# A change to a kernel

A Trainium2 kernel in raw Bass. Each change is traced through the code before it is run; then its result is given, and at the end why.

## The inputs

From the reference program:

~~~python
D_MODEL = 1024
BATCH = 1
SEQ = 128
DEPTH = 1
DEC_BATCH = 1
DEC_SEQ = 512
PAST_LEN = 256
GRID_W = 64
D_CONV = 512
CONV_K = 31
D_MLSTM = 512
N_HEADS = 4
HEAD_DIM = D_MLSTM // N_HEADS
CHUNK = 64
N_GROUPS = 4
EXPERTS_PER_GROUP = 4
N_EXPERTS = N_GROUPS * EXPERTS_PER_GROUP
TOP_K_IN_GROUP = 2
D_EXPERT = 256
N_ADA = 6
EPS = 1e-6
N_IN = 2 * D_CONV + 4 * D_MLSTM + 4 * N_HEADS + 2 * D_MODEL
kernel_name = 'hybrid_conv_mlstm_hmoe_diffusion_step'
_drawn_inputs = setup_inputs
def setup_inputs(seed: int = 0) -> dict:
    key = jax.random.key(seed)
    ks = jax.random.split(key, 32)
    nrm = lambda k, shape, s: jax.random.normal(k, shape, jnp.float32) * s
    D = D_MODEL
    f_bias = jnp.linspace(3.0, 6.0, N_HEADS, dtype=jnp.float32)
    gate_sel = jnp.array([0.0, 1.0], jnp.float32)[None, None, :, None]
    b_gates = nrm(ks[12], (DEPTH, 2, 2, N_HEADS), 0.1) + gate_sel * f_bias
    return {
        'x_prompt': nrm(ks[0], (BATCH, SEQ, D), 1.0),
        'x_sample': nrm(ks[1], (DEC_BATCH, DEC_SEQ, D), 1.0),
        'state_C': nrm(ks[2], (DEC_BATCH, DEPTH, 2, N_HEADS, HEAD_DIM, HEAD_DIM), 0.3),
        'state_n': nrm(ks[3], (DEC_BATCH, DEPTH, 2, N_HEADS, HEAD_DIM), 0.3),
        'state_m': nrm(ks[4], (DEC_BATCH, DEPTH, 2, N_HEADS), 0.5),
        'c': nrm(ks[5], (DEC_BATCH, D), 1.0),
        'c_ctx': nrm(ks[6], (D,), 1.0),
        'norm1_g': 1.0 + nrm(ks[7], (DEPTH, D), 0.05),
        'w_ada': nrm(ks[8], (DEPTH, D, N_ADA * D), 0.5 * D ** -0.5),
        'b_ada': nrm(ks[9], (DEPTH, N_ADA * D), 0.02),
        'w_in': nrm(ks[10], (DEPTH, D, N_IN), D ** -0.5),
        'b_in': nrm(ks[11], (DEPTH, N_IN), 0.02),
        'b_gates': b_gates,
        'w_dw': nrm(ks[13], (DEPTH, CONV_K, D_CONV), CONV_K ** -0.5),
        'b_dw': nrm(ks[14], (DEPTH, D_CONV), 0.02),
        'conv_ln_g': 1.0 + nrm(ks[15], (DEPTH, D_CONV), 0.05),
        'conv_ln_b': nrm(ks[16], (DEPTH, D_CONV), 0.02),
        'w_conv_out': nrm(ks[17], (DEPTH, D_CONV, D), D_CONV ** -0.5),
        'mlstm_hn_g': 1.0 + nrm(ks[18], (DEPTH, D_MLSTM), 0.05),
        'w_mlstm_out': nrm(ks[19], (DEPTH, D_MLSTM, D), D_MLSTM ** -0.5),
        'w_o': nrm(ks[20], (DEPTH, D, D), D ** -0.5),
        'norm2_g': 1.0 + nrm(ks[21], (DEPTH, D), 0.05),
        'w_rg': nrm(ks[22], (DEPTH, D, N_GROUPS), D ** -0.5),
        'b_rg': nrm(ks[23], (DEPTH, N_GROUPS), 0.01),
        'w_re': nrm(ks[24], (DEPTH, D, N_EXPERTS), D ** -0.5),
        'b_re': nrm(ks[25], (DEPTH, N_EXPERTS), 0.01),
        'w_e_gate': nrm(ks[26], (DEPTH, N_EXPERTS, D, D_EXPERT), D ** -0.5),
        'w_e_up': nrm(ks[27], (DEPTH, N_EXPERTS, D, D_EXPERT), D ** -0.5),
        'w_e_down': nrm(ks[28], (DEPTH, N_EXPERTS, D_EXPERT, D), D_EXPERT ** -0.5),
        'norm_final_g': 1.0 + nrm(ks[29], (D,), 0.05),
    }
def setup_inputs(seed=0):
    import zlib
    import numpy as np
    out = dict(_drawn_inputs(seed))
    spreads = {}
    factors = {'state_C': 8.0,
     'state_n': 8.0,
     'state_m': 8.0,
     'b_dw': 8.0,
     'conv_ln_g': 6.649,
     'conv_ln_b': 7.014,
     'mlstm_hn_g': 8.0,
     'norm2_g': 2.88,
     'b_rg': 8.0,
     'b_re': 7.197}
    for name, (base, spread) in spreads.items():
        noise = np.random.default_rng([zlib.crc32(name.encode()), seed]).standard_normal(out[name].shape)
        drawn = base * np.exp(spread * noise) if base else spread * noise
        out[name] = __import__('jax').numpy.asarray(drawn.astype(out[name].dtype))
    for name, factor in factors.items():
        out[name] = (out[name] * factor).astype(out[name].dtype)
    return out
~~~

## The kernel

This version passes the check below. Parts that the changes do not touch are left out, as marked.

~~~python
from contextlib import ExitStack
import concourse.bass as bass
from concourse import mybir
P = 128
D = 1024
KT = D // P
TP, TL = 128, 512
T = TP + TL
NT = T // P
HALF = T // 2
H, HD = 4, 128
DI = H * HD
# ... lines 13 to 20 left out
NE, GE, NG = 16, 4, 4
# ... lines 22 to 27 left out
NB = NE + OVER
NS = NB + NB % 2
LATE = 2
FILL_AT = NE - LATE
# ... lines 32 to 35 left out
FILL = (NS - FILL_AT) // 2
# ... lines 37 to 42 left out
ZERO_ROW = NS * CAP
# ... lines 44 to 46 left out
NGRP, GRP = 4, 32
# ... lines 48 to 57 left out
AX = mybir.AxisListType.X
MUL, ADD, SUB, MAX, MIN = ALU.mult, ALU.add, ALU.subtract, ALU.max, ALU.min
# ... lines 60 to 109 left out
TILES, TILES_OF = psum_tiles()
TILE_AT = {m: n for n, m in enumerate(TILES)}
# ... lines 112 to 126 left out
def build(nc, a, out):
# ... lines 128 to 136 left out
    y_d = nc.dram_tensor("y_d", [NS * CAP + 1, D], F32, kind="Internal").ap()
# ... lines 138 to 145 left out
    pick = keep("pick", [P, GRP])
# ... lines 147 to 234 left out
    iota = place("iota", R0 + 2 * K, [P, P])
# ... lines 236 to 238 left out
    slot_i = place("slot_i", R0 + 3 * K + 128, [P, NS], I32)
    expert_i = place("expert_i", R0 + 4 * K + 640, [P, NS], I32)
    pairs_i = place("pairs_i", R0 + 4 * K + 768, [P, 1], I32)
    h2t = place("h2t", 130 * K, [P, 2, KT, P])
    r1 = place("r1", 92 * K, [P, 20, NT * NE])
    oa = place("oa", 125 * K + 256, [P, 2, NT, P], BF16)
    ob = place("ob", CV0 + 5 * K + 512, [P, 2, NT, 2, NS], BF16)
    obh = place("obh", CV0 + 4 * K + 256, [P, 2, NT, NS])
    obw = place("obw", 128 * K, [P, 3, 2 * NT, NS], BF16)
    w3 = place("w3", CV0 + 7 * K, [P, 3, 2 * NT], BF16)
    wfrac = place("wfrac", CV0 + 7 * K + 64, [P, 2 * NT])
    wslot = place("wslot", CV0 + 7 * K + 128, [P, NS])
    orow = place("orow", 98 * K + 512, [P, NS - NE, NE])
    toff = place("toff", 99 * K + 704, [P, NT, NS])
    picks = place("picks", 99 * K + 512, [P, NT, NE], BF16)
# ... lines 254 to 273 left out
    g2row = place("g2row", 76 * K, [P, D])
# ... lines 275 to 287 left out
    plane = lambda n, w: r1[:, n, 0:NT * w].rearrange("p (t w) -> p t w", w=w)
    rexp = [plane(0, NG), plane(1, 1)]
    psum = top.enter_context(nc.psum_tensor("psum", [P, 8, 512], F32))
# ... lines 291 to 304 left out
    z_done = sem("z_done")
    z_free = sem("z_free")
    act_step = sem("act_step")
    dve_step = sem("dve_step")
# ... lines 309 to 344 left out
    h2_ss, h2_inv, h2_rstd, h2_dve, h2_pe, h2_ev, lg_done = (
        sem(n) for n in ("h2_ss", "h2_inv", "h2_rstd", "h2_dve", "h2_pe", "h2_ev", "lg_done"))
# ... lines 347 to 390 left out
    def ab_bank(n):
        return 2 * ((len(TILES) + n) % 2)
# ... lines 393 to 412 left out
    def chunk_used(eng, g):
        kind, i = UNITS[g]
        if kind == "mod":
            eng.wait_ge(z_done, i // 2 + 1)
        elif TILES_OF[g]:
            eng.wait_ge(z_done, TILES_OF[g][-1][0] + 1)
# ... lines 419 to 421 left out
            eng.wait_ge(wo_done, NT * (i // 2 + 1))
    def with_high(pe, dst, terms):
        for k, (lh, ll, rh) in enumerate(terms):
            pe.matmul(dst, lh, rh, start=(k == 0), stop=False)
            pe.matmul(dst, ll, rh, start=False, stop=False)
    def with_low(pe, dst, terms):
        for k, (lh, rl) in enumerate(terms):
            mm = pe.matmul(dst, lh, rl, start=False, stop=(k == len(terms) - 1))
        return mm
    def load_mod(eng, j, dst, landed):
        for v in range(2):
            eng.dma_start(dst[:, v, :], mod2_d[v:v + 1, j * D:(j + 1) * D].to_broadcast([P, D])).then_inc(landed, 16)
    LG_BANK = 2
    def logits_bank(t):
        return (4, 7)[t % 2]
    def h2_out(act, t, parts=range(2)):
        if t >= 2:
            act.wait_ge(lgt_pe, t - 1)
        for q in parts:
            act.wait_ge(h2_pe, 2 * t + q + 1)
            act.activation(h2t[:, t % 2, 4 * q:4 * q + 4, :],
                           psum[:, 5 + q, :].rearrange("p (k n) -> p k n", k=4), ACT.Copy).then_inc(h2_ev, 1)
    def logits_out(act, t):
        act.wait_ge(lgt_pe, t + 1)
        act.activation(lgt[:, t, :], psum[:, logits_bank(t), 0:P], ACT.Copy).then_inc(lgt_done, 1)
    def routing(dve, then):
        four = lambda n: r1[:, n, 0:80].rearrange("p (t g e) -> p t g e", t=NT, g=NG)
        full = lambda n: r1[:, n, 0:80].rearrange("p (t e) -> p t e", t=NT)
        col = lambda n: r1[:, n, 0:NT]
        over = lambda ap, w: ap.unsqueeze(2).to_broadcast([P, NT, w])
        desc = r1[:, 19, 0:NG]
        def first_max(src, top, hot, t1, t2):
            then(dve.tensor_reduce(top, src, AX, MAX))
            then(dve.tensor_tensor(t1, src, over(top, NG), ALU.is_ge))
            then(dve.tensor_tensor(t1, t1, desc.unsqueeze(1).to_broadcast([P, NT, NG]), MUL))
            then(dve.tensor_reduce(t2, t1, AX, MAX))
            then(dve.tensor_tensor(hot, t1, over(t2, NG), ALU.is_equal))
        gl, el = lg[:, :, 0:NG], lg[:, :, NG:20].rearrange("p t (g e) -> p t g e", g=NG)
        first_max(gl, col(2), plane(3, NG), plane(4, NG), col(5))
        then(dve.tensor_tensor(four(6), el, plane(3, NG).unsqueeze(3).to_broadcast([P, NT, NG, GE]), MUL))
        then(dve.tensor_reduce(plane(7, GE), four(6).rearrange("p t g e -> p t e g"), AX, ADD))
        first_max(plane(7, GE), col(8), plane(9, GE), plane(4, GE), col(5))
        then(dve.scalar_tensor_tensor(out=plane(10, GE), in0=plane(9, GE), scalar=NEG, in1=plane(7, GE), op0=MUL, op1=ADD))
        first_max(plane(10, GE), col(11), plane(12, GE), plane(4, GE), col(5))
        for n, hot in ((13, 9), (14, 12)):
            then(dve.tensor_tensor(four(n), plane(3, NG).unsqueeze(3).to_broadcast([P, NT, NG, GE]),
                                   plane(hot, GE).unsqueeze(2).to_broadcast([P, NT, NG, GE]), MUL))
        dve.tensor_tensor(picks[:, :, :], full(13), full(14), ADD).then_inc(picked, 1)
        dve.tensor_tensor(rexp[0], gl, over(col(2), NG), SUB).then_inc(rt_x, 1)
        dve.tensor_tensor(r1[:, 1, 0:NT], col(11), col(8), SUB).then_inc(rt_x, 1)
        dve.wait_ge(rt_x, 2)
        dve.wait_ge(rt_pe, 1)
        rf = r1[:, :, :].rearrange("p a b -> p (a b)")
        W = NT * NE
        pc, qc = rf[:, 6 * W:7 * W + NE], rf[:, 8 * W:9 * W + NE]
        tok = lambda ap: ap[:, 0:W].rearrange("p (t e) -> p t e", t=NT)
        pos, q, ov = tok(pc), tok(qc), qc[:, W:W + NE]
        incl, base, blk, place_in = r1[:, 10, 0:NE], r1[:, 10, NE:2 * NE], full(11), full(12)
        then(dve.tensor_copy(pc, psum[:, 5, 0:W + NE]))
        then(dve.tensor_scalar(pc[:, W:W + NE], pc[:, W:W + NE], -1.0, 0.0, ADD, MAX))
        then(dve.tensor_scalar(qc, pc, 1.0 / CAP, -(CAP - 1.0) / (2 * CAP), MUL, ADD))
        then(dve.tensor_scalar(qc, qc, ROUND, -ROUND, ADD, ADD))
        then(dve.tensor_tensor_scan(incl, ones[:, 0:NE], ov, 0.0, MUL, ADD))
        then(dve.tensor_tensor(base, incl, ov, SUB))
        then(dve.scalar_tensor_tensor(out=base, in0=base, scalar=float(NE - 1), in1=iota[:, 0:NE], op0=ADD, op1=SUB))
        wide = lambda ap: ap.unsqueeze(1).to_broadcast([P, NT, NE])
        then(dve.tensor_tensor(blk, q, wide(base), ADD))
        then(dve.scalar_tensor_tensor(out=blk, in0=q, scalar=0.0, in1=blk, op0=ALU.is_gt, op1=MUL))
        then(dve.tensor_tensor(blk, blk, wide(iota[:, 0:NE]), ADD))
        then(dve.scalar_tensor_tensor(out=place_in, in0=q, scalar=-float(CAP), in1=pos, op0=MUL, op1=ADD))
        then(dve.tensor_tensor(r1[:, 15:19, :].rearrange("p (w i) e -> p w i e", w=2),
                               r1[:, 13:15, :].unsqueeze(1).to_broadcast([P, 2, 2, NT * NE]),
                               r1[:, 11:13, :].unsqueeze(2).to_broadcast([P, 2, 2, NT * NE]), MUL))
        then(dve.tensor_reduce(r1[:, 2, 0:4 * NT].rearrange("p (a t) -> p a t", t=NT),
                          r1[:, 15:19, :].rearrange("p a (t e) -> p a t e", t=NT), AX, ADD))
        dve.tensor_tensor(obh[:, :, :, :].rearrange("p i t n -> p (i t) n"),
                          iota[:, 0:NS].unsqueeze(1).to_broadcast([P, 2 * NT, NS]),
                          r1[:, 2, 0:2 * NT].unsqueeze(2).to_broadcast([P, 2 * NT, NS]), ALU.is_equal).then_inc(picked, 1)
        dve.wait_ge(picked, 2)
        dve.tensor_tensor(oa[:, :, :, :].rearrange("p i t n -> p (i t) n"), iota[:, :].unsqueeze(1).to_broadcast([P, 2 * NT, P]),
# ... lines 502 to 507 stand in the diff
                                      op0=MUL, op1=ADD))
        dve.tensor_scalar(slot_i[:, :], r1[:, 17, 0:NS], float(EMPTY * P), None, ADD).then_inc(slots, 1)
    def slot_weights(dve, then):
        col = lambda n: r1[:, n, 0:NT]
        dve.wait_ge(rt_exp, 2)
        then(dve.tensor_reduce(col(7), rexp[0], AX, ADD))
        then(dve.reciprocal(col(7), col(7)))
        then(dve.tensor_scalar(col(8), r1[:, 1, 0:NT], 1.0, None, ADD))
        then(dve.reciprocal(col(8), col(8)))
        then(dve.tensor_tensor(wgt[:, 0, :], col(7), col(8), MUL))
        then(dve.tensor_tensor(wgt[:, 1, :], wgt[:, 0, :], r1[:, 1, 0:NT], MUL))
        both = wgt[:, :, :].rearrange("p i t -> p (i t)")
        then(dve.tensor_copy(w3[:, 0, :], both))
        then(dve.tensor_tensor(wfrac[:, :], both, w3[:, 0, :], SUB))
        then(dve.tensor_copy(w3[:, 1, :], wfrac[:, :]))
        then(dve.tensor_tensor(w3[:, 2, :], wfrac[:, :], w3[:, 1, :], SUB))
        hot = obh[:, :, :, :].rearrange("p i t n -> p (i t) n")
        for k in range(3):
            ins = dve.tensor_tensor(obw[:, k, :, :], hot, w3[:, k, :].unsqueeze(2).to_broadcast([P, 2 * NT, NS]), MUL)
        ins.then_inc(hots, 1)
    def late_weights(dve):
        dve.wait_ge(rt_pe, 3)
        dve.tensor_reduce(wslot[:, :], psum[:, 6, 4 * NS:7 * NS].rearrange("p (k n) -> p n k", k=3), AX, ADD).then_inc(tables, 1)
        dve.wait_ge(tables, 2)
    def late_tables(dve, then):
        pair_of = lambda n: r1[:, n, 0:2 * NT].rearrange("p (i t) -> p i t", i=2)
# ... lines 534 to 543 stand in the diff
        odds, pairs = r1[:, 18, 0:(OVER - 1) // 2], r1[:, 18, 8:9]
        then(dve.tensor_scalar(odds, iota[:, 1:OVER - 1:2], incl[:, NE - 1:NE], None, ALU.is_lt))
        then(dve.tensor_reduce(pairs, odds, AX, ADD))
        first_late, beyond = r1[:, 18, 9:10], pair_of(7)
        then(dve.tensor_scalar(first_late, pairs, 2.0 * CAP, float((NE + 1 - LATE) * CAP), MUL, ADD))
        then(dve.tensor_scalar(beyond, pair_of(6), first_late, None, ALU.is_ge))
        then(dve.scalar_tensor_tensor(out=beyond, in0=beyond, scalar=float(ZERO_ROW), in1=pair_of(6), op0=MUL, op1=MAX))
        dve.tensor_copy(row_i[:, :, :].rearrange("p t i -> p i t"), beyond)
        dve.tensor_copy(pairs_i[:, :], pairs).then_inc(tables, 1)
    def pair_count(eng):
        eng.wait_ge(tables, 2)
        return eng.value_load(pairs_i[0:1, 0:1], min_val=0, max_val=(OVER - 1) // 2) + NE // 2
    def buffer(b, s):
        return (0, 2, 1)[b % 3] if isinstance(b, int) and b < THREE_UNTIL else s
    def loads(b, s, u):
        return b // 3 + 1 if isinstance(b, int) and b < THREE_UNTIL else u + 1 - FEWER
    def raw_of(b, s, c):
        n = buffer(b, s)
        return third_raw[:, c, :] if n == 2 else w_raw[:, 2 * n + c, :]
    def low_of(b, s):
        n = buffer(b, s)
        return third_l[:, :, :] if n == 2 else w_l[:, 2 * n:2 * n + 2, :]
    def pair_slots(p):
        return (2 * p + 1, 1, p), (2 * p + 2, 0, p + 1)
    def experts_pool(pool):
        pool.wait_ge(picked, 2)
        pool.tensor_tensor(ob[:, :, :, 1, :], obh[:, :, :, :], toff[:, :, :].unsqueeze(1).to_broadcast([P, 2, NT, NS]),
                           MUL).then_inc(consts, 1)
        pool.wait_ge(h2_st, 16 * (NT + 1))
        pool.wait_ge(slots, 1)
        def carry(n, ap):
            pool.tensor_tensor(tick[:, n:n + 1], ap, ap, ADD)
        def gather(s, index):
            pool.indirect_dma_start(out=xg[:, s, :], out_offset=None, in_=h2_d,
                                    in_offset=bass.IndirectOffsetOnAxis(ap=index, axis=0),
                                    bounds_check=T - 1, oob_is_err=False).then_inc(xg_in[s], 16)
        def known_gather(b):
            if b >= 2:
                pool.wait_ge(xt_done, 2 * b - 2)
            gather(b % 2, slot_i[:, b:b + 1])
        def counted_gather(s, b):
            pool.wait_ge(xt_done, 2 * b - 2)
            carry(1, slot_i[:, 0:1])
            pool.tensor_copy(slot_b[:, s:s + 1], slot_i[:, bass.ds(b, 1)]).then_inc(slot_set, 1)
            pool.wait_ge(slot_set, b - (POOL_LOOP_AT + 2))
            carry(0, slot_b[:, s:s + 1])
            gather(s, slot_b[:, s:s + 1])
        def low(s, b):
            pool.wait_ge(d_hi, b + 1)
            n = buffer(b, s)
            pool.tensor_tensor(down_l[n][:, :], down_raw[n][:, :], down_h[:, s, :].bitcast(F32), SUB).then_inc(d_lo, 1)
        for b in range(3):
            known_gather(b)
        for b in range(POOL_LOOP_AT):
            known_gather(b + 3)
            low(b % 2, b)
        pairs = pair_count(pool)
        with pool.Fori(POOL_LOOP_AT // 2, pairs - 2) as p:
            for b, s, _ in pair_slots(p):
                counted_gather(1 - s, b + 3)
                low(s, b)
        counted_gather(0, 2 * pairs)
        low(1, 2 * pairs - 3)
        low(0, 2 * pairs - 2)
        low(1, 2 * pairs - 1)
        pool.wait_ge(y_st[0], 16 * (pairs + FILL))
        pool.wait_ge(y_st[1], 16 * (pairs - 1 + FILL))
        pool.wait_ge(xt_done, 4 * pairs + 2)
        carry(2, row_i[:, 0, 0:1])
        def rows_back(t, i, dst):
            pool.indirect_dma_start(out=dst, out_offset=None, in_=y_d,
                                    in_offset=bass.IndirectOffsetOnAxis(ap=row_i[:, t, i:i + 1], axis=0),
                                    bounds_check=ZERO_ROW).then_inc(yg_in[t], 16)
        for t in range(NT):
            rows_back(t, 0, ysum[:, t, :])
            rows_back(t, 1, xg[:, t, :] if t < APART else yx[:, t - APART, :])
        for t in POOL_SUMMED:
            pool.wait_ge(yg_in[t], 32)
            pool.tensor_tensor(ysum[:, t, :], ysum[:, t, :], yx[:, t - APART, :], ADD).then_inc(pool_sum, 1)
        pool.wait_ge(gate2_in, 16)
# ... lines 624 to 628 left out
    def _(sp):
        def gate_inputs():
            sp.wait_ge(consts, 14)
            sp.dma_start(y_d[ZERO_ROW:ZERO_ROW + 1, :].rearrange("o (a b) -> o a b", b=P // 2),
                         mask[0:1, 0, :].bitcast(F32).unsqueeze(1).to_broadcast([1, 2 * D // P, P // 2])).then_inc(h2_st, 16)
# ... lines 634 to 640 left out
        def late_rows():
# ... lines 642 to 645 left out
            sp.dma_start(g2bias[:, :], a["b_ada"][0:1, 5 * D:6 * D].to_broadcast([2, D])).then_inc(mod2_st, 16)
# ... lines 647 to 651 left out
            sp.dma_start(rb[:, 0:NG], a["b_rg"][0:1, :].to_broadcast([P, NG])).then_inc(late_in, 16)
            sp.dma_start(rb[:, NG:20], a["b_re"][0:1, :].to_broadcast([P, NE])).then_inc(late_in, 16)
# ... lines 654 to 656 left out
        for g in LOAD_ORDER:
# ... lines 658 to 670 left out
            if 0 <= n < NS - FILL_AT:
                sp.dma_start(y_d[(FILL_AT + n) * CAP:(FILL_AT + n + 1) * CAP, :],
                             a["x_sample"][0, (n % (NT - 1)) * P:(n % (NT - 1) + 1) * P, :]).then_inc(y_st[n % 2], 16)
            if g >= NRAW_ADA + RING and UNITS[g - RING][0] == "ada":
                ada = UNITS[g - RING][1]
                sp.wait_ge(z_free, TILE_AT["ada", ada] + 1)
# ... lines 677 to 679 left out
        def gate_up(b, s, pick):
            n = buffer(b, s)
            for c, name in enumerate(("w_e_gate", "w_e_up")):
# ... lines 683 to 690 left out
                sp.dma_start(dst.rearrange("p (k n) -> p k n", k=KT), pick(a[name], "(p k) n -> p k n")).then_inc(landed, 16)
        def down_weights(b, s, pick):
# ... lines 693 to 697 left out
            sp.dma_start(down_raw[n][:, :].rearrange("p (k n) -> p k n", k=2),
                         pick(a["w_e_down"], "(p k) n -> p k n")).then_inc(down_in[n], 16)
        def own(b):
            return lambda w, rows: w[0, b, :, :].rearrange(rows, p=P)
        def by_table(b):
            e = sp.value_load(expert_i[0:1, bass.ds(b, 1)], min_val=0, max_val=NE - 1)
# ... lines 704 to 750 left out
    def _(pool):
# ... lines 752 to 768 left out
        pool.affine_select(out=mask[:, 0, :], in_=mask[:, 0, :], compare_op=ALU.is_ge, fill=NEG, base=0,
                           pattern=[[1, P]], channel_multiplier=-1).then_inc(consts, 1)
        pool.affine_select(out=mask[:, 1, :], in_=mask[:, 1, :], compare_op=ALU.is_ge, fill=NEG, base=0,
                           pattern=[[-1, P]], channel_multiplier=1).then_inc(consts, 1)
        for g in range(NRAW_ADA, LOW_BY_DVE[0]):
            if g == UNIT_AT["k", 0]:
                pool.wait_ge(z_done, TILE_AT["gate", 0] + 1)
# ... lines 776 to 787 left out
    def _(pe):
# ... lines 789 to 794 left out
        def keep_clock(bank, n):
            for _ in range(n):
                pe.matmul(psum[:, bank, :], identb[:, :], onesb[:, :].unsqueeze(1).to_broadcast([P, 4, P]),
                          start=True, stop=True)
# ... lines 799 to 812 left out
        def mod_unit(g):
# ... lines 814 to 821 left out
            if half:
                mm.then_inc(z_done, 1)
        def tiny(block):
            pe.wait_ge(z_free, block + 1)
            for k in range(NGRP):
                mm = pe.matmul(psum[:, block % 2, 2 * k:2 * k + 2], modrow8[:, k * P:(k + 1) * P], pick[:, 0:2],
                               start=True, stop=True)
            mm.then_inc(tiny_done, 1)
        def open_tile(tile):
            if tile >= 2 and tile - 2 not in FIRST:
                pe.wait_ge(z_free, tile - 1)
            return bank_of(tile)
        def gemm(tile, wh, wl, hook=None):
            p = open_tile(tile)
            for k in range(KT):
# ... lines 837 to 843 left out
                if tile == len(TILES) - 1 and k < KT - 1:
                    mm.then_inc(h_free, 1)
            mm.then_inc(z_done, 1)
# ... lines 847 to 864 left out
        def first_units():
            pe.wait_ge(consts, 8)
            for _ in range(18):
                pe.matmul(psum[:, 4, :], onesb[:, :], onesb[:, :].unsqueeze(1).to_broadcast([P, 4, P]), start=True, stop=True)
# ... lines 869 to 881 left out
            keep_clock(4, 2)
            mod_unit(4)
            keep_clock(4, 4)
# ... lines 885 to 897 left out
            for k in range(KT // 2, KT):
                first_high(k)
                for j in range(2):
                    mm = first_low(j, k)
                    if k == KT - 1:
                        mm.then_inc(z_done, 1)
            pe.wait_ge(xt_free, 2 * NT)
            pe.wait_ge(mods_in, MOD_BLOCKS)
        def gate_groups():
# ... lines 907 to 916 left out
            mm.then_inc(z_done, 1)
        def gate_sum():
            pe.wait_ge(wg_lo, 1)
            pe.wait_ge(z_free, TILE_AT["gate", 0] + 1)
# ... lines 921 to 923 left out
        def turn_tokens(kind, h):
            pe.wait_ge(z_free, TILE_AT[kind, h] + 1)
# ... lines 926 to 934 left out
        def gates_turn():
            pe.wait_ge(gate_rows, 1)
            pe.wait_ge(turn_free, 2 * H)
            keep_clock(open_tile(TILE_AT["gma", 0]), 2)
# ... lines 939 to 943 left out
            for ci, (h, d) in enumerate(CHAINS):
                col = 64 + 32 * d + h
                mm = pe.matmul(psum[:, 7, ci * NT:(ci + 1) * NT], ident[64:128, col:col + 1].to_broadcast([64, P]),
                               gz[64:128, 4, (0 if d else P - 1):T:P], start=True, stop=True)
            mm.then_inc(gate_pe, 1)
        def exponents(ci):
# ... lines 950 to 952 left out
            row = stacked[:, 32 * d + h:32 * d + h + 1].to_broadcast([P, P])
            pe.matmul(psum[:, 4, :], row, rsplit[:, P:T], start=True, stop=False)
            pe.matmul(psum[:, 4, :], identb[:, :], mask[:, d:d + 1, :].to_broadcast([P, 4, P]), start=False, stop=True)
# ... lines 956 to 1024 left out
        for g, (kind, i) in enumerate(UNITS):
            if g <= NRAW_ADA or kind in ("wc", "wm", "wo"):
                continue
            if kind == "ada":
# ... lines 1029 to 1035 left out
                mm.then_inc(z_done, 1)
# ... lines 1037 to 1041 left out
            for j in range(2):
                n = 2 * i + j
                hook = chain_hook(n) if kind == "gma" else None
                if kind == "gma" and n == 0:
                    gates_turn()
                    keep_clock(bank_of(TILE_AT["gma", 0]), 3)
# ... lines 1048 to 1066 left out
        for half in range(2):
            g = UNIT_AT["wc", half]
            low_ready(g + 1)
            for m in range(4):
                for br in range(2):
                    n = 8 * half + 2 * m + br
                    if n >= 2:
                        pe.wait_ge(ab_free, n - 1)
                    else:
                        pe.wait_ge(z_free, len(TILES) - 1 + n)
                    p = ab_bank(n)
                    slot = (g + br) % RING
                    for k in range(4):
                        if half == 0 and m == 0:
                            pe.wait_ge(b_lo, 4 * br + k + 1)
                        cols = slice(k * 512 + m * P, k * 512 + (m + 1) * P)
                        hi, lo = w_h[:, slot, cols], w_l[:, slot, cols]
                        for x, (w, r) in enumerate(((hi, hh), (hi, hl), (lo, hh))):
                            for q in range(2):
                                mm = pe.matmul(psum[:, p + q, 0:HALF], w, r[:, 4 * br + k, q * HALF:(q + 1) * HALF],
                                               start=(k == 0 and x == 0), stop=(k == 3 and x == 2))
                    mm.then_inc(ab_done, 1)
        def turn_h2(t):
            pe.wait_ge(h2_dve, t + 1)
            for q in range(2):
                if t:
                    pe.wait_ge(h2_ev, 2 * t + q - 1)
                for k in range(4):
                    mm = turn(psum[:, 5 + q, k * P:(k + 1) * P], h2[:, t, 4 * q + k:D:KT])
                mm.then_inc(h2_pe, 1)
        def logits(t):
            pe.wait_ge(h2_ev, 2 * t + 2)
            pe.wait_ge(late_in, 16 * 4)
            if t >= 2:
                pe.wait_ge(lgt_done, t - 1)
            for k in range(KT):
                rows = slice(GRP * (k % NGRP), GRP * (k % NGRP + 1))
                mm = pe.matmul(psum[rows, logits_bank(t), 0:P], wr[:, k, :], h2t[:, t % 2, k, :], start=(k < NGRP),
                               stop=(k >= KT - NGRP))
            mm.then_inc(lgt_pe, 1)
        for half in range(2):
            for i in range(2):
                low_ready(UNIT_AT["wo", 2 * half + i])
            first = UNIT_AT["wo", 2 * half] % RING
            for t in range(NT):
                n = NT * half + t
                if n >= 4:
                    pe.wait_ge(wo_free, n - 3)
                else:
                    pe.wait_ge(ab_free, 15 + n // 2)
                for k in range(KT):
                    if n == 0:
                        pe.wait_ge(m_lo, k + 1)
                    l_hi, l_lo = mh[:, k, t * P:(t + 1) * P], ml[:, k, t * P:(t + 1) * P]
                    w_hi, w_lo = (w[:, first:first + 2, k * 256:(k + 1) * 256] for w in (w_h, w_l))
                    for x, (l, r) in enumerate(((l_hi, w_hi), (l_hi, w_lo), (l_lo, w_hi))):
                        mm = pe.matmul(psum[:, wo_bank(n), :], l, r, start=(k == 0 and x == 0),
                                       stop=(k == KT - 1 and x == 2))
                mm.then_inc(wo_done, 1)
        def group_sum(t):
            pe.wait_ge(lgt_done, t + 1)
            return pe.matmul(psum[:, LG_BANK, t * 20:(t + 1) * 20], lgt[:, t, :], pick[:, 0:20], start=True, stop=True)
        turn_h2(0)
        turn_h2(1)
        logits(0)
        turn_h2(2)
        logits(1)
        pe.wait_ge(wo_free, 2 * NT)
        group_sum(0)
        turn_h2(3)
        logits(2)
        group_sum(1)
        turn_h2(4)
        logits(3)
        group_sum(2)
        logits(4)
        group_sum(3)
        group_sum(4).then_inc(lg_done, 1)
        def gate2_products(n):
            pe.wait_ge(gate2_unit_in[n], 32)
            if n == 0:
                pe.wait_ge(mod2_st, 32)
            for k in range(KT):
                rows = slice(GRP * (k % NGRP), GRP * (k % NGRP + 1))
                mm = pe.matmul(psum[rows, n // 2, (n % 2) * 256:(n % 2 + 1) * 256], cs[:, k, :],
                               w_more[:, n, k * 256:(k + 1) * 256], start=(k < NGRP), stop=(KT - NGRP < k))
# ... lines 1153 to 1160 stand in the diff
                pe.matmul(psum[:, 5, t * NE:(t + 1) * NE], onesb[:, :], picks[:, s, :], start=(s == 0), stop=False)
            pe.matmul(psum[:, 5, t * NE:(t + 1) * NE], upper[:, :], picks[:, t, :], start=(t == 0), stop=True)
        for t in range(NT):
            mm = pe.matmul(psum[:, 5, NT * NE:(NT + 1) * NE], onesb[:, :], picks[:, t, :], start=(t == 0),
                           stop=(t == NT - 1))
# ... lines 1166 to 1171 stand in the diff
                pe.wait_ge(consts, 18)
            mm = pe.matmul(psum[:, 6, 0:2 * NS], oa[:, n // NT, n % NT, :], ob[:, n // NT, n % NT, :, :],
                           start=(n == 0), stop=(n == 2 * NT - 1))
        mm.then_inc(rt_pe, 1)
        def turn_x(s, u, b):
            pe.wait_ge(xg_in[s], 16 * u + 16)
            for q in range(2):
                if not (isinstance(b, int) and b == 0):
                    pe.wait_ge(x_lo, 2 * b + q - 1)
                for k in range(4):
                    mm = turn(psum[:, 2 + q, k * P:(k + 1) * P], xg[:, s, 4 * q + k:D:KT])
                mm.then_inc(xt_done, 1)
        def turn_act(b, first=False):
            pe.wait_ge(act_done, b + 1)
            if not first:
                pe.wait_ge(a_lo, b)
            for j in range(2):
                mm = turn(psum[:, 4, j * P:(j + 1) * P], act_[:, j:DE:2])
            mm.then_inc(at_done, 1)
        def down(s, b, first=False, last=False):
            wh, wl = down_h[:, s, :], down_l[buffer(b, s)][:, :]
            cols = lambda w, j, q: w[:, j * D + q * 512:j * D + (q + 1) * 512]
            pe.wait_ge(a_lo, b + 1)
            pe.wait_ge(d_hi, b + 1)
            if last:
                pe.wait_ge(y_dve, b + 1)
            elif not first:
                pe.wait_ge(y_act, b)
                pe.wait_ge(y_dve, b)
            for q in range(2):
                with_high(pe, psum[:, 5 + q, :], [(ah[:, j, :], al[:, j, :], cols(wh, j, q)) for j in range(2)])
            pe.wait_ge(d_lo, b + 1)
            for q in range(2):
                mm = with_low(pe, psum[:, 5 + q, :], [(ah[:, j, :], cols(wl, j, q)) for j in range(2)])
            mm.then_inc(e_used, 1)
        def slot(b, s, u, first=False, last=False):
            if not first:
                turn_act(b - 1, isinstance(b, int) and b == 1)
            if not first and not last:
                turn_x(1 - s, u + s, b + 1)
            wh, wl = w_h[:, 2 * s:2 * s + 2, :], low_of(b, s)
            both = lambda w, k: w[:, :, k * DE:(k + 1) * DE]
            pe.wait_ge(x_lo, 2 * b + 2)
            pe.wait_ge(e_hi, 2 * b + 2)
            with_high(pe, psum[:, s, :], [(xh[:, s, k, :], xl[:, s, k, :], both(wh, k)) for k in range(KT)])
            if first:
                turn_x(1, 0, 1)
            pe.wait_ge(e_lo, 2 * b + 2)
            with_low(pe, psum[:, s, :], [(xh[:, s, k, :], both(wl, k)) for k in range(KT)]).then_inc(gu_done, 1)
            if not first:
# ... lines 1222 to 1232 stand in the diff
        for n in range(2 * NT):
            mm = pe.matmul(psum[:, 6, 4 * NS:7 * NS], oa[:, n // NT, n % NT, :], obw[:, :, n, :],
                           start=(n == 0), stop=(n == 2 * NT - 1))
        mm.then_inc(rt_pe, 1)
        for b in range(LOOP_AT):
            slot(b, b % 2, b // 2, b == 0)
        pairs = pair_count(pe)
        with pe.Fori(LOOP_AT // 2, pairs - 1) as p:
            for one in pair_slots(p):
                slot(*one)
        slot(*pair_slots(pairs - 1)[0])
        slot(*pair_slots(pairs - 1)[1], last=True)
        def add_rows(t, late, q, start=False, stop=False):
            cols = slice(q * 512, (q + 1) * 512)
            for rows in (y_hi, y_lo):
                mm = pe.matmul(psum[:, LAST_BANK[t] + q, :], onehot[late][:, t, :], rows[late][:, cols],
                               start=(start and rows is y_hi), stop=(stop and rows is y_lo))
            return mm
        def add_gathered(t, stop):
            if t in SUMMED:
                pe.wait_ge(hots, SUMMED[t])
            else:
                pe.wait_ge(pool_sum, POOL_SUM + POOL_SUMMED[t])
            for q in range(2):
                mm = pe.matmul(psum[:, LAST_BANK[t] + q, :], ident[:, :], ysum[:, t, q * 512:(q + 1) * 512],
                               start=False, stop=stop)
            return mm
        turn_act(2 * pairs)
        pe.wait_ge(hots, 3)
        pe.wait_ge(y_dve, 2 * pairs + 1)
        for q in range(2):
            add_rows(0, 0, q, start=True)
        down(0, 2 * pairs, last=True)
        for q in range(2):
            add_rows(1, 0, q, start=True)
        def add_late(t):
            if t == 4:
                pe.wait_ge(f_out, 1)
            for late in range(LATE):
                if late == 0 and t <= 1:
                    continue
                for q in range(2):
                    if t == 0:
                        pe.wait_ge(y_dve, 2 * pairs + 2 + q)
                    mm = add_rows(t, late, q, start=(late == 0), stop=(t == 0))
            return mm
        add_gathered(0, False)
        add_late(0).then_inc(f_both, 1)
        add_late(1)
        for t in range(1, NT):
            if t == 2:
                add_late(2)
                add_late(3)
            if t == 4:
                add_late(4)
            mm = add_gathered(t, True)
            mm.then_inc(f_both, 1)
    @block.scalar
    def _(act):
        def raw_hi(g):
            raw_landed(act, g)
            if NRAW_ADA < g < NRAW_ADA + RING:
                chunk_used(act, g - RING - 1)
            act.activation(w_h[:, g % RING, :], w_raw[:, g % RING, :], ACT.Copy).then_inc(hi_done, 1)
        pair = lambda tile, rows=slice(0, P): psum[rows, bank_of(tile):bank_of(tile) + 2, 0:HALF]
        halves = lambda ap: ap.rearrange("p (q n) -> p q n", q=2)
        for row, src in VROWS:
            n = src.shape[0] // P
            act.dma_start(vrow[row:row + n, :], src.rearrange("(r p) -> r p", p=P)).then_inc(
                c_in if row in (V_CTX, V_C) else vec_in, 16)
        act.dma_start(drow[:, :], a["w_dw"][0].rearrange("k (c p) -> (k c) p", p=P)).then_inc(vec_in, 16)
        act.dma_start(wgr[:, :, :], a["w_in"][0, :, C_IF:C_MA].rearrange("(k p) n -> p k n", p=P)).then_inc(gw_in, 16)
        act.wait_ge(zeroed, 1)
        act.wait_ge(pe_start, 1)
        act.activation(cs[:, :, 0:2], psum[:, 7, 128:144].rearrange("p (v k) -> p k v", v=2), ACT.Silu).then_inc(cs_done, 1)
        for t in range(BY_ACT):
            act.wait_ge(x_in[t], 16)
            act.activation(junk[:, t, :], x5[:, t, :], ACT.Square, accum_out=rms[:, t:t + 1]).then_inc(x_ss, 1)
        act.wait_ge(consts, 7)
        act.activation(rms[:, 31:32], ones[:, 0:1], ACT.Sqrt)
# ... lines 1313 to 1366 left out
        def merge_gate(i):
            tile = TILE_AT["gma", i]
            act.wait_ge(z_done, tile + 1)
            act.activation(halves(sga[:, i, :]), pair(tile), ACT.Identity,
                           bias=vcol[:, V_BMA + i:V_BMA + i + 1]).then_inc(z_free, 1)
# ... lines 1372 to 1407 left out
        def evacuate(tile, kind, i):
# ... lines 1409 to 1424 left out
            if (kind, i) == ("gmb", 7):
# ... lines 1426 to 1430 left out
                for h in range(H):
                    if CT + h < KT - 1:
                        act.wait_ge(h_free, CT + h + 1)
                    else:
                        act.wait_ge(z_done, tile + 1)
                    act.activation(hh[:, CT + h, :], hmt[:, h, :], ACT.Copy).then_inc(b_hi, 1)
            act.wait_ge(z_done, tile + 1)
            bias = lambda base: vcol[:, base + i:base + i + 1]
            def z(dst, func, base, **more):
                act.activation(halves(dst), pair(tile), func, bias=bias(base), **more).then_inc(z_free, 1)
            if kind == "ada":
                if i > NRAW_ADA:
                    act.wait_ge(mod_st, 32 * (i - NRAW_ADA))
                act.activation(modrow[:, :], psum[:, bank_of(tile), 0:256], ACT.Copy).then_inc(z_free, 1)
# ... lines 1445 to 1450 left out
            elif kind == "gate":
                act.wait_ge(h_lo, KT)
                act.activation(halves(gz[:, 2, :]), pair(tile), ACT.Copy).then_inc(z_free, 1)
# ... lines 1454 to 1471 left out
            elif kind == "q":
                act.wait_ge(u_done, CT)
                act.activation(halves(qt[:, i, :]), pair(tile), ACT.Identity, bias=bqs[:, i:i + 1],
                               scale=QS).then_inc(z_free, 1)
# ... lines 1476 to 1505 left out
        def mod_out(block):
            act.wait_ge(z_done, block + 1)
            if block:
                act.wait_ge(tiny_done, block)
            act.activation(modrow8[:, :], psum[:, block % 2, :], ACT.Copy).then_inc(z_free, 1)
# ... lines 1511 to 1605 left out
        act.dma_start(gfb[:, :], a["norm_final_g"].rearrange("(o n) -> o n", o=1).to_broadcast([P, D])).then_inc(gate2_in, 16)
        def gate2_rows(n):
            act.wait_ge(z_done, len(TILES) + 2 * n + 2)
            act.activation(g2row[:, n * 512:(n + 1) * 512], psum[:, n, :], ACT.Copy).then_inc(z_free, 1)
# ... lines 1610 to 1618 left out
        for v in range(2):
            act.wait_ge(z_done, len(TILES) + 5 + v)
            act.activation(bg2[:, v, :].rearrange("p (q n) -> p q n", q=2), psum[:, 2 - 2 * v:4 - 2 * v, :],
                           ACT.Copy).then_inc(z_free, 1)
# ... lines 1623 to 1697 left out
    def _(dve):
        steps = [0]
        def then(ins):
            steps[0] += 1
            ins.then_inc(dve_step, 1)
            dve.wait_ge(dve_step, steps[0])
        dve.memset(cs[:, :, :], 0.0).then_inc(zeroed, 1)
        dve.wait_ge(consts, 2)
        dve.tensor_reduce(pick[:, :], ident[:, :].rearrange("p (j v) -> p v j", j=NGRP), AX, ADD).then_inc(pick_done, 1)
# ... lines 1707 to 1734 left out
        for i in range(2):
# ... lines 1736 to 1738 left out
            vec = lambda base: vcol[:, base + first:base + first + NGRP].unsqueeze(2).to_broadcast([P, NGRP, 2])
# ... lines 1740 to 1757 left out
        for d in range(2):
            for f in range(2):
                ins = dve.tensor_copy(gsel[:, 64 * f + 32 * d:64 * f + 32 * d + H], pick[:, 8 * d + 4 * f:8 * d + 4 * f + H])
        ins.then_inc(wg_lo, 1)
        def conv_input(c):
            dve.wait_ge(z_free, TILE_AT["a", c] + 1)
# ... lines 1764 to 1812 left out
        then(dve.scalar_tensor_tensor(out=gz[0:64, 1, :], in0=gz[0:64, 1, :], scalar=0.0, in1=gz[0:64, 2, :], op0=MIN,
                                      op1=SUB))
# ... lines 1815 to 1834 left out
        dve.tensor_tensor(gz[0:64, 1, :].rearrange("p (t n) -> p t n", t=NT), gz[0:64, 5, :].rearrange("p (t n) -> p t n", t=NT),
                          mprev[:, :].unsqueeze(2).to_broadcast([64, NT, P]), ADD).then_inc(gate_max, 1)
# ... lines 1837 to 1873 left out
        def forward_share(a0, a1):
            then(dve.tensor_tensor(hf[:, a0:a1, :], num[:, a0:a1, 0:HD],
                                   dn[:, 2, a0:a1].unsqueeze(2).to_broadcast([P, a1 - a0, HD]), MUL))
# ... lines 1877 to 1924 left out
        then(dve.tensor_reduce(hrs[:, 0, :], hsq[:, :, :], AX, ADD))
# ... lines 1926 to 1928 left out
        dve.tensor_tensor(heads, heads, hrs[:, 1, :].unsqueeze(2).to_broadcast([P, H * NT, HD]), MUL).then_inc(hn_scaled, 1)
# ... lines 1930 to 1939 left out
        for h in range(H):
# ... lines 1941 to 1945 left out
            dve.wait_ge(z_free, TILE_AT["o", h] + 1)
# ... lines 1947 to 1970 left out
        then(dve.tensor_reduce(mrow[0:MP, :, :], mrow8[0:MP, :, :].rearrange("p (v j) c -> p v c j", v=2), AX, ADD))
        then(dve.tensor_tensor(mrow[0:MP, :, :], mrow[0:MP, :, :], mbias[0:MP, :].unsqueeze(1).to_broadcast([MP, 2, 4 * D // P]), ADD))
        dve.scalar_tensor_tensor(out=mrow[64:96, 0:2, :], in0=mrow[64:96, 0:2, :], scalar=1.0,
                                 in1=mg2[64:96, :].unsqueeze(1).to_broadcast([32, 2, 4 * D // P]),
# ... lines 1975 to 2005 left out
        then(dve.tensor_tensor_scan(iota[:, :], ones[:, :], ones[:, :], -1.0, MUL, ADD))
        then(dve.tensor_tensor(tmp[:, 0, 0:P], ident[:, :], iota[:, :], MUL))
        then(dve.tensor_reduce(tokcol[:, :], tmp[:, 0, 0:P], AX, ADD))
        then(dve.tensor_scalar(upper[:, :], iota[:, :], tokcol[:, :], None, ALU.is_gt))
# ... lines 2010 to 2044 left out
        then(dve.tensor_scalar(r1[:, 19, 0:NG], iota[:, 0:NG], -1.0, float(NG), MUL, ADD))
        then(dve.tensor_scalar(toff[:, :, :], iota[:, 0:NT].unsqueeze(2).to_broadcast([P, NT, NS]), -float(EMPTY), None, ADD))
        dve.wait_ge(late_in, 16 * 4)
        dve.wait_ge(lg_done, 1)
        then(dve.tensor_tensor(lg[:, :, :], psum[:, LG_BANK, 0:NT * 20].rearrange("p (t n) -> p t n", t=NT),
                               rb[:, :].unsqueeze(1).to_broadcast([P, NT, 20]), ADD))
# ... lines 2051 to 2071 left out
        def one_hots(last):
# ... lines 2073 to 2075 left out
            for j in range(LATE):
                ins = dve.scalar_tensor_tensor(out=tokrel[:, j, :], in0=iota[:, 0:NT], scalar=-float(P),
                                               in1=tokf[:, j:j + 1].to_broadcast([P, NT]), op0=MUL, op1=ADD)
            then(ins)
            for j in range(LATE):
                ins = dve.tensor_tensor(onehot[j][:, :, :], iota[:, :].unsqueeze(1).to_broadcast([P, NT, P]),
                                        tokrel[:, j, :].unsqueeze(2).to_broadcast([P, NT, P]), ALU.is_equal)
# ... lines 2083 to 2133 left out
        dve.wait_ge(z_free, len(TILES) + 4)
# ... lines 2135 to 2174 left out
~~~

## The check

Each version is built for the chip and then run in the instruction-level simulator with its race detector on. The run must end, and the outputs must be finite and agree with the reference within bounds. A version can fail by a data race, a semaphore race, a deadlock, NaN or inf, wrong values, a read of memory that it has not written, or a refusal by the build. The simulator fills memory that was never written with NaN and refuses most reads of bytes that still belong to an earlier tile.

## Change 1, to the kernel above

~~~diff
--- before.py
+++ after.py
@@ -502,6 +502,10 @@
                           r1[:, 2, 2 * NT:4 * NT].unsqueeze(2).to_broadcast([P, 2 * NT, P]), ALU.is_equal)
         ins = dve.tensor_scalar(ob[:, :, :, 0, :], obh[:, :, :, :], tokcol[:, :], None, MUL)
         ins.then_inc(hots, 1)
+        over_e = r1[:, 19, 0:NS - NE]
+        then(dve.tensor_tensor(orow[:, :, :], iota[:, 0:NS - NE].unsqueeze(2).to_broadcast([P, NS - NE, NE]),
+                               incl.unsqueeze(1).to_broadcast([P, NS - NE, NE]), ALU.is_ge))
+        then(dve.tensor_reduce(over_e, orow[:, :, :], AX, ADD))
         dve.wait_ge(rt_pe, 2)
         then(dve.tensor_copy(r1[:, 16, 0:2 * NS], psum[:, 6, 0:2 * NS]))
         then(dve.scalar_tensor_tensor(out=r1[:, 17, 0:NS], in0=r1[:, 16, NS:2 * NS], scalar=float(P), in1=r1[:, 16, 0:NS],
@@ -534,10 +538,7 @@
         incl = r1[:, 10, 0:NE]
         places = r1[:, 2, 2 * NT:4 * NT].rearrange("p (i t) -> p i t", i=2)
         then(dve.scalar_tensor_tensor(out=pair_of(6), in0=pair_of(2), scalar=float(CAP), in1=places, op0=MUL, op1=ADD))
-        over_e = r1[:, 17, 0:NS - NE]
-        then(dve.tensor_tensor(orow[:, :, :], iota[:, 0:NS - NE].unsqueeze(2).to_broadcast([P, NS - NE, NE]),
-                               incl.unsqueeze(1).to_broadcast([P, NS - NE, NE]), ALU.is_ge))
-        then(dve.tensor_reduce(over_e, orow[:, :, :], AX, ADD))
+        over_e = r1[:, 19, 0:NS - NE]
         then(dve.tensor_scalar(over_e, over_e, float(NE - 1), None, MIN))
         dve.tensor_copy(expert_i[:, 0:NE], iota[:, 0:NE])
         dve.tensor_copy(expert_i[:, NE:NS], over_e)
@@ -1153,8 +1154,13 @@
             mm = pe.matmul(psum[0:GRP, n // 2, (n % 2) * 256:(n % 2 + 1) * 256], ident[0:2, 0:GRP],
                            g2bias[:, n * 256:(n + 1) * 256], start=False, stop=True)
             mm.then_inc(z_done, 1)
+        def gate2_spread(v, q):
+            return pe.matmul(psum[:, 2 - 2 * v + q, :], pick[:, v:v + 1].to_broadcast([P, P]), g2row[:, q * 512:(q + 1) * 512],
+                             start=True, stop=True)
         for n in range(2):
             gate2_products(n)
+        pe.wait_ge(z_free, len(TILES) + 1)
+        gate2_spread(1, 0)
         pe.wait_ge(picked, 1)
         for t in range(NT):
             for s in range(t):
@@ -1166,6 +1172,7 @@
         mm.then_inc(rt_pe, 1)
         for n in range(2, 4):
             gate2_products(n)
+        gate2_spread(0, 0)
         pe.wait_ge(hots, 1)
         for n in range(2 * NT):
             if n == 0:
@@ -1222,11 +1229,8 @@
                 down(1 - s, b - 1, isinstance(b, int) and b == 1)
         pe.wait_ge(z_free, len(TILES) + 2)
         for v in range(2):
-            for q in range(2):
-                mm = pe.matmul(psum[:, 2 - 2 * v + q, :], pick[:, v:v + 1].to_broadcast([P, P]), g2row[:, q * 512:(q + 1) * 512],
-                               start=True, stop=True)
-            mm.then_inc(z_done, 1)
-        keep_clock(4, 3)
+            gate2_spread(v, 1).then_inc(z_done, 1)
+        keep_clock(4, 5)
         pe.wait_ge(z_free, len(TILES) + 4)
         turn_x(0, 0, 0)
         pe.wait_ge(hots, 2)
~~~

### Trace

1. The diff, hunk by hunk.
- Hunk 1 (DVE, `routing`): builds `orow` and reduces it into `over_e = r1[:, 19, 0:NS - NE]`, placed between the `hots` increment and `dve.wait_ge(rt_pe, 2)`.
- Hunk 2 (DVE, `late_tables`): removes that pair of instructions, whose result was in `r1` plane 17, and reads plane 19.
- Hunk 3 (PE): defines `gate2_spread(v, q)` on bank `2 - 2*v + q`. It adds a wait on `z_free` for `len(TILES) + 1` and calls spread(1, 0), bank 0, before `picked`.
- Hunk 4 (PE): calls spread(0, 0), bank 2, after `gate2_products(3)`.
- Hunk 5 (PE): leaves only the q = 1 spreads, banks 3 and 1, each with a `z_done` increment. `keep_clock(4, 3)` becomes `keep_clock(4, 5)`.

2. Plane 19: is anything live in it? It holds `desc = r1[:, 19, 0:NG]`, written under `then` before the logits are added. The only printed readers are the three `first_max` calls, and each multiply there is under `then`. They all complete before `picks`, far ahead of the new write. A second `routing` pass would need `desc` again, but the printed code has no such pass. The write after read is closed by DVE's own `dve_step` waits.

3. Does anything overwrite plane 19 before `late_tables` reads it? In `routing` the widest write is `r1[:, 15:19, :]`, planes 15 to 18. The tail uses planes 16 and 17. `pc` and `qc` start at planes 6 and 8 and spill NE elements into planes 7 and 9. `slot_weights` writes planes 7 and 8. `late_tables` writes `pair_of(6)`, `pair_of(7)` and plane 18. `rexp` is planes 0 and 1. None reaches 19.
Lines 2051 to 2071 are left out. Width: `expert_i` has 128 bytes before `pairs_i`, so NS is at most 32 and NS-NE at most 16, within a plane of 80.

4. Is `incl` final when the moved comparison reads it? `incl = r1[:, 10, 0:NE]` is written by the scan under `then`. `base` is the next 16 columns. Plane 10 was `plane(10, GE)` earlier, and its readers were finished through `then`. Nothing later writes the `incl` columns of plane 10. `iota` is written long before. The operands equal those of the old place, so the values are the same.

5. `orow` now gets its bytes earlier. Does that touch a neighbour? It starts at 98K + 512. `r1` starts at 92K and takes 20 * 80 * 4 = 6400 B, ending at 98K + 256. With at most 16 rows of 64 B, `orow` ends by 99K + 512, exactly where `picks` starts. Pool may still be reading `toff` (99K + 704), and neither it nor `picks` overlaps. `oa` is at 125K + 256 and `obw` at 128K. `obh` and `ob` are at CV0 offsets, and CV0 is not printed. The other placements in lines 254 to 287 are partly left out, so no overlap is shown.

6. Ordering of the new DVE pair. `orow` is written under `then`, so `dve_step` completion is waited for before the reduction reads it. The Trainium skill warns that DVE's DRAIN does not make a same-engine read after write safe; the wait does. The reduction is also under `then`, and the later `tensor_scalar(over_e, ...)` follows it. `steps[0]` grows in emission order, so counts still match. The old pair is gone, and with it only its own two waits. The final `MIN` and the copy to `expert_i` remain. The DVE now does this work before waiting on `rt_pe` 2, which PE raises without needing it: PE needs `hots` 1, already issued. No cycle.

7. Counting `z_done` on PE, with L = `len(TILES)`. `gate2_products(0..3)` raise it to L+1, L+2, L+3, L+4. Old spreads gave L+5 and L+6. New: `gate2_spread(v, 1).then_inc(z_done, 1)` for v = 0, then 1, gives L+5 and L+6. The q = 0 calls raise nothing. ACT's `gate2_rows(n)` waits for L + 2n + 2, so L+2 and L+4. Its bg2 copies wait for L+5 + v. All unchanged.

8. Is `g2row[:, 0:512]` written before spread(1, 0)? `gate2_rows(0)` copies `psum[:, 0, :]` into that half and then increments `z_free`. The first 10 or so uses of `z_free` end at L: PE waits for `len(TILES) - 1 + n` with n up to 1 in the conv output. `gate2_rows(0)` therefore makes L+1, `gate2_rows(1)` L+2, and the bg2 copies L+3 and L+4, matching PE's later waits on L+2 and L+4. Could another increment meet L+1? Only `gate2_rows(1)` and the bg2 copies, and they wait for `z_done` L+4, L+5 and L+6, which PE posts after the new wait. So the wait identifies the first copy.

9. Bank 0. Products 0 and 1 write its two 256-column halves, and ACT reads the whole bank. Spread(1, 0) overwrites it after L+1, so read and write are ordered and no bank is shared at once. It uses `start=True`, which clears the bank's bits and overwrites. Products 2 and 3 go to `n // 2` = bank 1. Position counts go to bank 5, the slot table to bank 6, and clock matmuls to bank 4. Nothing else writes bank 0 until `slot(0, ...)`, which follows the wait on L+4. The v = 0 pass does not write bank 0 either.

10. Bank 2 is also `LG_BANK`. Can spread(0, 0) land before DVE has read the logits? The DVE reads `psum[:, LG_BANK, 0:NT * 20]` under `then`, and only much later issues `picks ... then_inc(picked, 1)`. PE waits on `picked` 1 before the counts, and spread(0, 0) is behind that wait in PE's queue. Spread(1, 0), issued before `picked`, goes to bank 0, not 2. Had v = 0 been the early one, this would be a conflict; v = 1 is the safe choice. Earlier output-projection users of the banks are closed by `pe.wait_ge(wo_free, 2 * NT)`.

11. Spread(0, 0) reads only `g2row[:, 0:512]`, while ACT may be writing `g2row[:, 512:1024]` in `gate2_rows(1)`. These are disjoint bytes. ACT reads bank 1 while PE writes bank 2, and later bank 6. Spread(1, 1) writes bank 1 only after L+2. Spread(0, 1) reads the second half, also after L+2.

12. ACT's reads. For v = 0 it waits L+5 and reads `psum[:, 2:4]`: bank 2 by spread(0, 0), bank 3 by spread(0, 1). For v = 1 it waits L+6 and reads banks 0 and 1. The q = 0 matmuls carry no increment, but the Trainium skill's TensorE page states that MATMULs start and complete in program order, so the later increment covers them. During the v = 0 copy, PE may write bank 1, which ACT is not reading.

13. Deadlock through the new early wait? `gate2_rows(0)` needs `z_done` L+2, already posted. Its place in ACT's queue is in left-out lines 1610 to 1618. If the exponentials on `rt_x` precede it, `rt_x` comes from DVE after `lg_done` and before `dve.wait_ge(rt_pe, 1)`, so it needs nothing behind PE's new wait. `logits_out(4)` is already finished, since `group_sum(4)` waited for it. Only an unseen ACT wait on routing results could close a cycle; none is printed.

14. Operands: `pick[:, v:v + 1].to_broadcast([P, P])` and a 512-column fp32 slice are what the removed loop used, and one output fills one bank. `keep_clock(4, 5)` writes bank 4. Its last logits reader, `logits_out(4)`, was waited for by `group_sum(4)`, and `turn_act` rewrites it later with no reader between. Two more such matmuls change no value.

15. Weighing. The riskiest new access is spread(0, 0) on the logits bank, closed by `pe.wait_ge(picked, 1)` behind DVE's completed read. Next is spread(1, 0) on bank 0, closed by `z_free` L+1. Plane 19 and `orow` close on printed lines apart from hidden placements. The remaining doubt is ACT's unseen order around `gate2_rows(0)`. The forecast is a pass.

Verdict before the run: it passes the check (chance of passing: 88 in 100).

### Result

The version passed the check.

## Why change 1 passed

A near version failed with a data race:

~~~text
PsumBankConflict: PSUM bank conflict (core 0): PE WRITE(psum) and the earlier DVE READ(psum) both use PSUM bank 2, partitions 0-31, and nothing orders them: the earlier instruction is DVE instruction #557 and engine PE is only synchronized with DVE instructions through #554.
Prior Instruction I-8111 : DVE TensorTensor wait:S[lg_done]>=1 out=[dt.float32@lg_set:[[100, 128], [1, 100]]] in=[dt.float32@psum_set+1024:[[4096, 128], [1, 100]], dt.float32@rb_set:[[20, 128], [0, 5], [1, 20]]] op=AluOpType.add  update:S[dve_step]++1
[cut]
~~~

From that version to this one:

~~~diff
--- before.py
+++ after.py
@@ -1161,5 +1161,5 @@
             gate2_products(n)
         pe.wait_ge(z_free, len(TILES) + 1)
-        gate2_spread(0, 0)
+        gate2_spread(1, 0)
         pe.wait_ge(picked, 1)
         for t in range(NT):
@@ -1173,5 +1173,5 @@
         for n in range(2, 4):
             gate2_products(n)
-        gate2_spread(1, 0)
+        gate2_spread(0, 0)
         pe.wait_ge(hots, 1)
         for n in range(2 * NT):
~~~

The change moves two broadcast matmuls of `gate2_spread` ahead of the final `z_free` waits, and bank `2 - 2 * v + q` decides what each may overwrite. Bank 2 is also `LG_BANK`, which DVE reads in the `tensor_tensor` that adds `rb` to the logits.

The easiest break is a bank 2 write before that read is ordered. In this version the call ahead of `pe.wait_ge(picked, 1)` is `gate2_spread(1, 0)`, bank 0. Its last reader is `gate2_rows(0)`, covered by `pe.wait_ge(z_free, len(TILES) + 1)`. The bank 2 call, `gate2_spread(0, 0)`, stands after `picked`. DVE increments `picked` only after the logits read has completed under `then`.

The near version had the two calls swapped. Its message names the PE write and the DVE read `psum_set+1024` of 100 columns, waiting on `lg_done`, both in bank 2, with PE synchronized only through DVE #554 and the read being #557. `z_free` orders PE after ACT's copy, not after that DVE read. The rule, that two engines' accesses to one bank and quadrant need an order, is in the message and on the Trainium skill's PSUM page, which says such a collision is a hardware error.

The trace in hindsight. The forecast was right. Step 10 decided it: it placed the v = 0 write behind `picked` and said that an early v = 0 call would conflict, which the near run confirms. Step 9 closed bank 0 and step 12 the missing increments on the q = 0 matmuls. One phrase of step 8 is false: `z_free` has far more than "10 or so" uses before L, since the printed tiles include `("gmb", 7)` and the four-head `o` tiles besides the `gma`, `q` and `gate` tiles. The count L itself, and so the wait on L+1, stands. Steps 3 and 5 left hidden lines and placements open, and step 13 left ACT's order around `gate2_rows(0)` open. The pass settles, for the simulator, that no deadlock arises there and that no race or wrong value comes from plane 19 or `orow`. It settles nothing about the chip.

To carry over. When a matmul is moved ahead of a wait, work out its PSUM bank from the index expression and look for every other user of that bank, such as a DVE read of logits, then find the wait on PE's queue that follows that reader.
